# A change to a kernel

A Trainium2 kernel in raw Bass for eight cores. Each change is traced through the code before it is run; then its result is given, and at the end why.

## The inputs

From the reference program:

~~~python
D_MODEL = 1024
BATCH = 4
SEQ = 8192
DEPTH = 1
CHUNK = 64
MIX_WIDTH = D_MODEL
CONV_WIDTH = MIX_WIDTH // 2
CONV_GROUPS = 8
CONV_K = 3
GMLP_WIDTH = MIX_WIDTH - CONV_WIDTH
GMLP_HEADS = 8
GMLP_HEAD_DIM = GMLP_WIDTH // GMLP_HEADS
GMLP_BLOCK = 128
D_FF = 4 * D_MODEL
IN_PROJ = 3 * CONV_WIDTH + 2 * GMLP_WIDTH
EPS = 1e-6
kernel_name = "hybrid_conv_gmlp_parallel_block"
def setup_inputs(seed: int = 0) -> dict:
    key = jax.random.key(seed)
    ks = jax.random.split(key, 16)
    f32 = jnp.float32
    nrm = lambda k, shape, scale: (jax.random.normal(k, shape, f32) * scale)
    return {
        "x": jax.random.normal(ks[0], (BATCH, SEQ, D_MODEL), f32),
        "norm1_g": 1.0 + nrm(ks[1], (DEPTH, D_MODEL), 0.02),
        "w_in": nrm(ks[2], (DEPTH, D_MODEL, IN_PROJ), D_MODEL ** -0.5),
        "conv_w": nrm(ks[3], (DEPTH, CONV_WIDTH, CONV_K), CONV_K ** -0.5),
        "gmlp_ln_g": 1.0 + nrm(ks[4], (DEPTH, GMLP_WIDTH), 0.02),
        "gmlp_ln_b": nrm(ks[5], (DEPTH, GMLP_WIDTH), 0.02),
        "gmlp_ws": nrm(ks[6], (DEPTH, GMLP_HEADS, GMLP_BLOCK, GMLP_BLOCK), GMLP_BLOCK ** -0.5),
        "gmlp_bs": 1.0 + nrm(ks[7], (DEPTH, GMLP_HEADS, GMLP_BLOCK), 0.02),
        "out_norm_conv_g": 1.0 + nrm(ks[8], (DEPTH, CONV_WIDTH), 0.02),
        "out_norm_gmlp_g": 1.0 + nrm(ks[9], (DEPTH, GMLP_WIDTH), 0.02),
        "w_out": nrm(ks[10], (DEPTH, MIX_WIDTH, D_MODEL), MIX_WIDTH ** -0.5),
        "norm2_g": 1.0 + nrm(ks[11], (DEPTH, D_MODEL), 0.02),
        "w_up": nrm(ks[12], (DEPTH, D_MODEL, D_FF), D_MODEL ** -0.5),
        "w_down": nrm(ks[13], (DEPTH, D_FF, D_MODEL), D_FF ** -0.5),
        "final_g": 1.0 + nrm(ks[14], (D_MODEL,), 0.02),
    }
~~~

## The kernel

This version passes the check below. Parts that the changes do not touch are left out, as marked.

~~~python
import contextlib
import random
import numpy as np
import concourse.bass as bass
import concourse.mybir as mybir
from concourse.bass_utils import run_bass_kernel_spmd
F32 = mybir.dt.float32
BF16 = mybir.dt.bfloat16
F16 = mybir.dt.float16
ALU = mybir.AluOpType
AF = mybir.ActivationFunctionType
NCORES = 8
D = 1024
SEQ = 8192
BATCH = 4
TOK = SEQ * BATCH // NCORES
MT = 512
NMT = TOK // MT
NGRP = NMT // 2
EPS = 1e-6
NPRM = 52
HW = 32
KB = 1024
PG = 512
TH = 256
ENGS = ("pe", "act", "dve", "pool", "sp")
DMA_FIRST, DMA_LAT = 2.3, {"sp": 2.0, "act": 2.0, "pool": 3.5}
class Op:
    __slots__ = ("eng", "fn", "dma_key", "deps", "needs_inc", "sem", "semval", "waits", "idx", "occ", "dur",
                 "nbytes", "preds", "succs", "npred", "ready_t", "start", "finish", "key", "banks", "opens", "late",
                 "margin", "packet",
                 "fixed")
class Bank:
    def __init__(self, log):
        self.ops, self.left, self.phys = [], 0, None
        self.full, self.seeded = True, False
        log.append(self)
    def __getitem__(self, ix):
        return Late(self, lambda t: t[ix])
    def keys(self):
        return [("ps", id(self))]
class Late:
    def __init__(self, bank, fn):
        self.bank, self.fn = bank, fn
    def rearrange(self, *a, **k):
        return Late(self.bank, lambda t: self.fn(t).rearrange(*a, **k))
    def ap(self):
        return self.fn(self.bank.phys)
def real(x):
    return x.ap() if isinstance(x, Late) else x
class Queues:
    def __init__(self, rate=310e3):
        self.rate, self.t, self.work = rate, DMA_FIRST, {"sp": [], "pool": []}
    def drain(self, work, until):
        t, end = self.t, {"sp": self.t, "pool": self.t}
        a, b = work["sp"], work["pool"]
        while (a or b) and t < until:
            heads = [q[0] for q in (a, b) if q]
            total = sum(h[1] for h in heads)
            step = min(min(h[0] / h[1] for h in heads) * total / self.rate, until - t)
            t += step
            for n, q in (("sp", a), ("pool", b)):
                if q:
                    q[0][0] -= step * self.rate * q[0][1] / total
# ... lines 65 to 68 left out
    def issue(self, eng, t, nbytes, weight):
        if t > self.t:
            self.drain(self.work, t)
            self.t = t
        self.work[eng].append([float(nbytes), weight])
        return self.drain({q: [list(x) for x in w] for q, w in self.work.items()}, 1e9)[eng] + DMA_LAT[eng]
class Sched:
    def __init__(self):
        self.ops = []
        self.last_w = {}
        self.readers = {}
    def add(self, eng, fn, reads=(), writes=(), occ=0.1, dur=None, dma_key=None, nbytes=0, key=None, banks=(), margin=0.0,
            packet=1.0):
        op = Op()
        op.margin, op.packet = margin, packet
        op.eng, op.fn, op.dma_key, op.idx, op.nbytes = eng, fn, dma_key, len(self.ops), nbytes
        op.occ = occ
        op.dur = occ + 0.09 if dur is None else dur
        op.key, op.fixed = op.idx if key is None else key, key is not None
        op.banks = banks
        op.opens = None
        for b in banks:
            if not b.ops:
                op.opens = b
            b.ops.append(op)
            b.left += 1
        op.deps, op.needs_inc, op.sem, op.semval, op.waits = [], False, None, None, []
# ... lines 96 to 106 left out
        for k in reads:
            self.readers.setdefault(k, []).append(op)
        for k in writes:
            self.last_w[k] = op
            self.readers[k] = []
        deps.pop(id(op), None)
        op.deps = list(deps.values())
        self.ops.append(op)
        return op
    def schedule(self, phys, rounds=8, tries=120):
# ... lines 117 to 121 left out
        for t in range(tries + 1):
            if t:
                for o, k in best[5].items():
                    o.key = k if o.fixed else k + rnd.gauss(0, 0.3)
            for _ in range(3 if t else rounds + 1):
                for op, deps in base:
                    op.deps = deps
                    for b in op.banks:
                        b.left = len(b.ops)
                keys = {op: op.key for op, _ in base}
                order = self.place([op for op, _ in base], phys)
                if len(order) < len(base):
                    break
                est = max(o.finish for o in order)
                times = {o: (o.start, o.finish) for o in order}
                goal = sum(self.replay(order, d) for d in draws) / len(draws)
                if best is None or goal < best[0]:
                    best = (goal, order, [(o, o.deps) for o in order],
# ... lines 140 to 186 left out
        def dur(o):
            return o.dur if o.dma_key is None else o.occ + o.nbytes / dma_rate + DMA_LAT[o.eng] + 2 * o.margin
# ... lines 189 to 212 left out
    def place(self, ops, phys, lat=0.12):
# ... lines 214 to 231 left out
        while True:
            best = None
            for e in ENGS:
# ... lines 235 to 239 left out
                def ready_at(o):
                    if o.opens is None:
                        return o.ready_t
                    if len(free) <= reserve and o.idx > unopened[max(0, min(len(free), len(unopened)) - 1)]:
                        return 1e9
                    return max(o.ready_t, soon_full if o.opens.seeded else soon)
                horizon = max(t_free[e], min(ready_at(o) for o in lst))
                if horizon >= 1e9:
# ... lines 248 to 270 left out
            if op.dma_key is not None:
                op.finish = queues.issue(op.eng, st + op.occ, op.nbytes, op.packet) + op.margin
            else:
                op.finish = st + op.dur - op.occ + occ
            order.append(op)
            for b in op.banks:
                b.left -= 1
                if b.left == 0:
                    last = [o for o in b.ops if o.eng != "pe"] + [o for o in b.ops if o.eng == "pe"][-1:]
                    free.append([b.phys, max(o.finish for o in b.ops) + lat, last, b.full])
            for sc in op.succs:
                sc.npred -= 1
                sc.ready_t = max(sc.ready_t, op.finish + lat)
                if sc.npred == 0:
                    ready[sc.eng].append(sc)
        return order
    def resolve(self):
        keys = []
        for op in self.ops:
            op.waits = [d for d in op.deps if not (d.eng == "pe" and op.eng == "pe")]
            for d in op.waits:
                d.needs_inc = True
            if op.dma_key is not None:
                op.needs_inc = True
                if op.dma_key not in keys:
                    keys.append(op.dma_key)
        return keys
    def assign(self, eng_sems, dma_sems):
        cnt = {e: 0 for e in ENGS}
        dcnt = {}
        for op in self.ops:
            if op.dma_key is not None:
                dcnt[op.dma_key] = dcnt.get(op.dma_key, 0) + 16
                op.sem, op.semval = dma_sems[op.dma_key], dcnt[op.dma_key]
            elif op.needs_inc:
                cnt[op.eng] += 1
                op.sem, op.semval = eng_sems[op.eng], cnt[op.eng]
        self.final_dma = dict(dcnt)
# ... lines 309 to 325 left out
                ins.then_inc(op.sem, 1)
class Arena:
    def __init__(self, nc, base):
        self.nc, self.base = nc, base
    def buf(self, name, off, shape, dt):
        esz = 4 if dt == F32 else 2
        n = int(np.prod(shape))
        t = self.nc.alloc_sbuf_tensor_at(name, [128] + list(shape), dt, offset=self.base + off)
        return Buf(t, off, n * esz // (shape[0] if len(shape) > 1 else 1))
class Buf:
    def __init__(self, t, off, stride):
        self.t, self.off, self.stride = t, off, stride
    def __getitem__(self, ix):
        return self.t[ix]
    def keys(self, i=0, n=1):
        a = self.off + i * self.stride
        b = self.off + (i + n) * self.stride
        return [("sb", p) for p in range(a // PG, (b + PG - 1) // PG)]
    def cols(self, i, n, lo, hi):
        return [("sb", p) for j in range(i, i + n) for p in
                range((self.off + j * self.stride + lo) // PG, (self.off + j * self.stride + hi + PG - 1) // PG)]
def build_program():
    nc = bass.Bass("TRN2", target_bir_lowering=False)
    S = Sched()
    def din(name, shape):
        return nc.dram_tensor(name, shape, F32, kind="ExternalInput").ap()
    xT = din("xT", [NMT, 128, 8 * MT])
    xq = din("xq", [NMT, 128, 4, 4 * TH])
    xh = din("xh", [128, 8, HW])
    prm_d = din("prm", [128, NPRM])
    bsf_d = din("bsf", [128, 4, 128])
    wst_d = din("wst", [128, 8, 128])
    win_d = din("win", [5, 2, 128, 2048])
    wo_d = din("wo", [2, 128, 4 * 1024])
    wup_d = din("wup", [16, 128, 2048])
    wdn_d = din("wdn", [16, 128, 2048])
    oT = nc.dram_tensor("oT", [NMT, 128, 8 * MT], F32, kind="ExternalOutput").ap()
    x1_d = nc.dram_tensor("x1_s", [NMT, 128, 8 * MT], F32, kind="Internal").ap()
    es = contextlib.ExitStack()
    with es:
        base = (nc.sbuf_base + 1023) // 1024 * 1024
        ar = Arena(nc, base)
        PS = [es.enter_context(nc.psum_tensor(f"PS{i}", [128, MT], F32)) for i in range(8)]
        PRM = ar.buf("PRM", 0, [NPRM], F32)
        ONESD = ar.buf("ONESD", 256, [128], BF16)
        ONESE = ar.buf("ONESE", 512, [128], BF16)
        ONE1 = ar.buf("ONE1", 768, [64], F16)
        SMALL = ar.buf("SMALL", 1 * KB, [64], F32)
        IDN = ar.buf("IDN", 1280, [2, 128], F16)
        BIAS = ar.buf("BIAS", 2 * KB, [4, 128], F32)
        WST = ar.buf("WST", 4 * KB, [8, 128], F16)
        BIASK = BIAS.keys(0, 4)
        EPST = SMALL[:, 0:1]
        LNS, LNR, WMEAN, MSV = SMALL[:, 4:8], SMALL[:, 8:12], SMALL[:, 16:24], SMALL[:, 24:28]
        EPS2T = SMALL[:, 1:2]
        o = 6
        WV, WC, WX, WU, WB = [ar.buf(f"WIN{i}", (o + 14 * i) * KB, [7, 4, TH], F16) for i in range(5)]
        WIN = [WV, WU, WC, WX, WB]
        HD = ar.buf("HD", (o + 70) * KB, [4, 4, TH], F16)
        HR = [ar.buf("HR0", (o + 152) * KB, [4, 4, TH], F16), ar.buf("HR1", (o + 78) * KB, [4, 4, TH], F16)]
        WO = ar.buf("WO", (o + 86) * KB, [7, 4, MT], F16)
        YN = ar.buf("YN", (o + 114) * KB, [7, 4, TH], F16)
        Z = ar.buf("Z", (o + 128) * KB, [4, 640], F32)
        YA = ar.buf("YA", (o + 138) * KB, [4, MT], F32)
        VH = ar.buf("VH", (o + 146) * KB, [4, MT], F16)
        RSX = ar.buf("RSX", (o + 150) * KB, [MT], F32)
        V = ar.buf("V", (o + 160) * KB, [4, MT], F32)
        XQ = ar.buf("XQ", (o + 160) * KB, [4, 4, TH], BF16)
        YB = ar.buf("YB", (o + 168) * KB, [4, MT], F32)
        OB = [ar.buf(f"OB{i}", (o + 176 + 8 * i) * KB, [4, MT], F32) for i in range(2)]
        T = ar.buf("T", (o + 192) * KB, [4, TH], F32)
        DUMP = [ar.buf(f"DUMP{i}", (o + 192 + i) * KB, [MT], BF16) for i in range(2)]
        SQ = ar.buf("SQ", (o + 192) * KB, [4, MT], BF16)
        RSY = ar.buf("RSY", (o + 196) * KB, [MT], F32)
        MSB = [ar.buf(f"MSB{i}", (o + 198 + i) * KB, [MT], BF16) for i in range(2)]
        H2 = ar.buf("H2", o * KB, [7, 4, MT], F16)
        RING = [ar.buf(f"RING{i}", (o + 28 + 7 * i) * KB, [7, 4, 128], F16) for i in range(6)]
        A2 = ar.buf("A2", (o + 70) * KB, [8, 7, MT], BF16)
        SN = [ar.buf(f"SN{i}", (o + 132 + 6 * i) * KB, [3, MT], F32) for i in range(3)]
        SN4 = ar.buf("SN4", (o + 150) * KB, [MT], F32)
        RS2 = [ar.buf(f"RS2{i}", (o + 126 + 2 * i) * KB, [MT], F32) for i in range(3)]
        XS = [ar.buf(f"XS{i}", (o + 152 + 4 * i) * KB, [2, MT], F32) for i in range(2)]
        FSQ = [ar.buf(f"FSQ{i}", (o + a) * KB, [2, MT], BF16) for i, a in enumerate((160, 162, 152, 154))]
        RSL = [ar.buf(f"RSL{i}", (o + 164 + 2 * i) * KB, [MT], F32) for i in range(2)]
        EM = [ar.buf(f"EM{i}", (2 + i) * KB, [MT], BF16) for i in range(4)]
        R = [ar.buf("RA", (o + 168) * KB, [8, MT], F32), ar.buf("RB", (o + 184) * KB, [8, MT], F32)]
        assert base + (o + 200) * KB <= nc.sbuf_top
        XH = YB[:, 0, 0:8 * HW].rearrange("p (k j) -> p k j", k=8)
        RSH = YB[:, 1, 0:HW]
        CH = YB[:, 2, 0:4 * HW].rearrange("p (c j) -> p c j", c=4)
        ZH = YB[:, 3, 0:4 * HW].rearrange("p (c j) -> p c j", c=4)
        HQ = [ar.buf("HQ0", (o + 138) * KB, [8, HW], BF16), ar.buf("HQ1", (o + 139) * KB, [8, HW], F16)]
        SQH, HH = HQ[0][:, :, :], HQ[1][:, :, :]
        WSB = [ar.buf(f"WSB{i}", (o + 176 + 2 * i) * KB, [MT], F32) for i in range(3)]
        BSF = WSB[2][:, :].rearrange("p (c i) -> p c i", c=4)
        WSF = [WSB[i][:, :].rearrange("p (h i) -> p h i", h=4) for i in range(2)]
        G1, G2, GF, GCONV, GGM, GLN, BLN, CW = 0, 8, 16, 24, 28, 32, 36, 40
        CONST, ONES = [("const",)], [("const0",)]
        def pcol(b, k):
            return PRM[:, b + k:b + k + 1]
        rot = {}
        def nxt(name, n):
            v = rot.get(name, 0)
            rot[name] = (v + 1) % n
            return v
        banks = []
        def bank8(full=True):
            b = Bank(banks)
            b.full = full
            return b
        def pe(bank, mms, reads):
            def fn(e):
                ins = None
                for (o_, l, r, st, sp) in mms:
                    ins = e.matmul(real(o_), lhsT=l, rhs=r, start=st, stop=sp, skip_group_check=True)
                return ins
            occ = sum(max(r.shape[-1], 64) for (_o, _l, r, _s, _p) in mms) / 2370.0
            S.add("pe", fn, reads=reads, writes=bank.keys(), occ=occ, dur=occ + 0.2, banks=[bank])
        def act(out, in_, func, reads, writes, n=MT, **kw):
            aps = sum(1 for v in kw.values() if not isinstance(v, (int, float)))
            S.add("act", lambda e: e.activation(out=real(out), in_=real(in_), func=func, **kw), reads=reads,
                  writes=writes, occ=(n / 1.2 + 100 + 70 * aps) / 1000, dur=(n / 1.2 + 290 + 70 * aps) / 1000,
                  banks=[v.bank for v in (in_, out) if isinstance(v, Late)])
        def fork(src, dst):
            dst.seeded = True
            act(dst[:, :], src[:, :], AF.Identity, src.keys(), dst.keys())
        def dve(fn, reads, writes, n=MT, rate=1, src=None):
            S.add("dve", fn, reads=reads, writes=writes, occ=(n / rate + 90) / 960,
                  dur=(n / rate + 237) / 960, banks=[src.bank] if isinstance(src, Late) else [])
        def tt(out, in0, in1, op, reads, writes, n=MT, rate=1):
            dve(lambda e: e.tensor_tensor(out=out, in0=real(in0), in1=in1, op=op), reads, writes, n, rate, in0)
        def stt(out, in0, scalar, in1, op0, op1, reads, writes, n=MT):
            dve(lambda e: e.scalar_tensor_tensor(out=out, in0=real(in0), scalar=scalar, in1=in1, op0=op0, op1=op1),
                reads, writes, n + 53, 1, in0)
        def scale(ap, col, keys, n):
            dve(lambda e: e.tensor_scalar(out=ap, in0=ap, scalar1=col, scalar2=None, op0=ALU.mult), keys + CONST,
                keys, n, 4)
        def dma(eng, out, in_, reads, writes, dkey, nbytes, key=None, margin=0.5, packet=1.0, **kw):
            S.add(eng, lambda e: e.dma_start(out=out, in_=in_, **kw), reads=reads, writes=writes, dma_key=dkey,
                  nbytes=nbytes, occ=0.6 if eng == "sp" else 1.0, key=key, margin=margin, packet=packet)
        def rstd(out_ap, bank, n, writes, power=-0.5, eps=EPST):
            act(out_ap, bank[:, 0:n], AF.Ln, bank.keys() + ONES, writes, n=n, bias=eps, scale=1.0)
            act(out_ap, out_ap, AF.Exp, writes, writes, n=n, scale=power)
        def halve(q, n):
            h = n // 2
            tt(q[:, 0:h, :], q[:, 0:h, :], q[:, h:n, :], ALU.add, q.keys(0, n), q.keys(0, h), n=h * MT, rate=2)
        def stats(src, q, ones, extra):
            bank = bank8()
            for j in (0, 2):
                act(q[:, j:j + 2, :], src[:, j:j + 2, :], AF.Square, src.keys(j, 2), q.keys(j, 2), n=2 * MT)
            halve(q, 4)
            pe(bank, [(bank[:, :], ones[:, :], v, j == 0, j == 2) for j, v in enumerate((q[:, 0, :], q[:, 1, :], extra[:, :]))],
               q.keys(0, 2) + extra.keys() + ONES)
            return bank
        def first(n=[-1000]):
            n[0] += 1
            return n[0]
        def load_x(m, chain=None, n=2):
            for j in range(0, 4, n):
                after = [] if chain is None else chain[-3]
                landed = [("landed", "x", m, j)]
                dma("pool", HR[m % 2][:, j:j + n, :, :], xq[m, :, j:j + n, :].rearrange("p q (k t) -> p q k t", k=4),
                    after, HR[m % 2].keys(j, n) + landed, ("xl", m % 2, j), 4 * 128 * 1024 * n,
                    key=first() if m < 2 else None, margin=0.5 if m < 2 else 2.0, packet=1.7)
                if chain is not None:
                    chain.append(landed)
        QUAD = ((3, 2), (4, 1))
        def h_sums(m):
            v = HR[m % 2]
            tt(HD[:, 0:2, :, :], v[:, 0:2, :, :], v[:, 1:3, :, :], ALU.subtract, v.keys(0, 3), HD.keys(0, 2), n=8 * TH,
               rate=2)
            tt(HD[:, 2, :, :], HD[:, 1, :, :], v[:, 0, :, :], ALU.subtract, HD.keys(1) + v.keys(0), HD.keys(2), n=4 * TH,
               rate=2)
            tt(HD[:, 3, :, :], v[:, 3, :, :], HD[:, 2, :, :], ALU.add, HD.keys(2) + v.keys(3), HD.keys(3), n=4 * TH,
               rate=2)
        def form(m, b):
            h, i = (HD, (0, 2, 5, 6).index(b)) if b in (0, 2, 5, 6) else (HR[m % 2], b - 1)
            return h[:, i, :, :], h.keys(i)
# ... lines 504 to 518 left out
        def halo():
            act(SQH, XH, AF.Square, YB.keys(0), HQ[0].keys(), n=256)
            bank = bank8(False)
            pe(bank, [(bank[:, 0:HW], ONESD[:, :], SQH[:, k, :], k == 0, k == 7) for k in range(8)],
               HQ[0].keys() + ONES)
            rstd(RSH, bank, HW, YB.keys(1))
            tt(HH, XH, RSH.unsqueeze(1).broadcast_to([128, 8, HW]), ALU.mult, YB.keys(0, 2), HQ[1].keys(), n=8 * HW)
        WQ = ((0, 3), (1, 2))
        def halo_part(w, read):
            bank = bank8(False)
            pe(bank, [(bank[:, HW * c:HW * (c + 1)], w[:, WQ[k // 4][c // 2], k % 4, 128 * (c % 2):128 * (c % 2) + 128],
                       HH[:, k, :], k == 0, k == 7) for c in range(4) for k in range(8)], HQ[1].keys() + w.keys(0, 4))
            read(bank[:, 0:4 * HW].rearrange("p (c j) -> p c j", c=4), bank)
        def halo_c():
            halo_part(WC, lambda v, b: act(CH, v, AF.Identity, b.keys(), YB.keys(2), n=4 * HW))
        def halo_x():
            halo_part(WX, lambda v, b: tt(ZH, v, CH, ALU.mult, b.keys() + YB.keys(2), YB.keys(3), n=4 * HW))
            dve(lambda e: e.tensor_copy(out=Z[:, :, 126:128], in_=ZH[:, :, HW - 2:HW]), YB.keys(3),
                [k for c in range(4) for k in Z.cols(c, 1, 504, 512)], n=8)
        def quad(b, i, h, off=0):
            lo = off + TH * h
            return b[:, 2 * i:2 * i + 2, lo:lo + TH], b.cols(2 * i, 2, 4 * lo, 4 * (lo + TH))
        def two(bank):
            return bank[:, :].rearrange("p (u t) -> p u t", u=2)
        def copy(dst, bank):
            act(dst[0], two(bank), AF.Identity, bank.keys(), dst[1])
        def plus(dst, bank):
            tt(dst[0], two(bank), dst[0], ALU.add, bank.keys() + dst[1], dst[1])
        def times(dst, bank):
            tt(dst[0], two(bank), dst[0], ALU.mult, bank.keys() + dst[1], dst[1])
# ... lines 549 to 564 left out
        def tprod(m, w):
            def prod(bank, p, first, last):
                a, b = p
                h, hk = form(m, b)
                pe(bank, [(bank[:, TH * u:TH * (u + 1)], w[:, a, k, 128 * u:128 * (u + 1)], h[:, k, :],
                           first and u == 0 and k == 0, last and k == 3) for u in range(2) for k in range(4)],
                   hk + w.keys(a))
            return prod
        def plain(w, evac):
            for oc in range(4):
                bank = bank8()
                for kk in range(2):
                    for h in range(2):
                        q, i = WQ[kk][oc // 2], QUAD[kk][h] - 1
                        pe(bank, [(bank[:, TH * h:TH * (h + 1)], w[:, q, k, 128 * (oc % 2):128 * (oc % 2) + 128],
                                   HR[0][:, i, k, :], kk == 0 and h == 0 and k == 0, kk == 1 and k == 3) for k in range(4)],
                           HR[0].keys(i) + w.keys(q))
                evac(oc, bank)
        def plain_v():
            for t in range(4):
                bank = bank8()
                for kk in range(2):
                    i, u = QUAD[kk][t // 2] - 1, 128 * (t % 2)
                    w, wk = ((WV[:, 0:4:3, :, :], WV.keys(0) + WV.keys(3)), (WV[:, 1:3, :, :], WV.keys(1, 2)))[kk]
                    pe(bank, [(bank[:, :], HR[0][:, i, k, u:u + 128], w[:, :, k, :], kk == 0 and k == 0, kk == 1 and k == 3)
                              for k in range(4)], HR[0].keys(i) + wk)
                act(V[:, t, :], bank[:, :], AF.Identity, bank.keys(), V.keys(t))
        def stage_v(m):
            def vprod(bank, p, first, last):
                a, b = p
                h, hk = form(m, b)
                pe(bank, [(bank[:, TH * u:TH * (u + 1)], h[:, k, 128 * u:128 * (u + 1)], WV[:, a, k, :],
                           first and u == 0 and k == 0, last and k == 3) for u in range(2) for k in range(4)],
                   hk + WV.keys(a))
            def vq(i, h):
                return V[:, 2 * h:2 * h + 2, TH * i:TH * (i + 1)], V.cols(2 * h, 2, 4 * TH * i, 4 * TH * (i + 1))
            if m:
                unit(vprod, lambda b: copy(vq(0, 0), b), lambda b: copy(vq(1, 0), b),
                     vq(0, 1), vq(1, 1))
            else:
                plain_v()
            for hh in range(2):
# ... lines 607 to 616 left out
        def gated(m, w, y):
            if m == 0:
                o_ = 128 if y is Z else 0
                plain(w, lambda c, b: tt(y[:, c, o_:o_ + MT], b[:, :], y[:, c, o_:o_ + MT], ALU.mult,
                                         b.keys() + y.cols(c, 1, 4 * o_, 4 * o_ + 2048),
                                         y.cols(c, 1, 4 * o_, 4 * o_ + 2048)))
                return
            t1, t2 = (T[:, 0:2, :], T.keys(0, 2)), (T[:, 2:4, :], T.keys(2, 2))
            off = 128 if y is Z else 0
            unit(tprod(m, w), lambda b: times(quad(y, 0, 0, off), b), lambda b: times(quad(y, 1, 0, off), b), t1, t2)
            v = y[:, :, off + TH:off + 2 * TH]
            k = y.cols(0, 4, 4 * (off + TH), 4 * (off + 2 * TH))
            tt(v, T[:, :, :], v, ALU.mult, T.keys(0, 4) + k, k, n=2 * MT)
        def stage_c(m):
            if m == 0:
                return plain(WC, lambda c, b: act(Z[:, c, 128:640], b[:, :], AF.Identity, b.keys(),
                                                  Z.cols(c, 1, 512, 2560)))
            unit(tprod(m, WC), lambda b: copy(quad(Z, 0, 0, 128), b), lambda b: copy(quad(Z, 1, 0, 128), b),
                 quad(Z, 0, 1, 128), quad(Z, 1, 1, 128))
        def stage_x(m):
# ... lines 637 to 647 left out
            act(Z[:, :, 126:128], Z[:, :, 638:640], AF.Identity, [k for c in range(4) for k in Z.cols(c, 1, 2552, 2560)],
                [k for c in range(4) for k in Z.cols(c, 1, 504, 512)], n=8)
        def stage_s(m):
            for c in range(4):
                bS = bank8()
                pe(bS, [(bS[64 * hh:64 * hh + 64, t * 128:(t + 1) * 128],
                         VH[:, t, (2 * c + hh) * 64:(2 * c + hh + 1) * 64], WST[:, 2 * c + hh, :], t == 0, True)
                        for t in range(4) for hh in range(2)], VH.keys(0, 4) + WST.keys(0, 8))
                bias_b = BIAS[:, c, :].unsqueeze(1).broadcast_to([128, 4, 128])
                stt(YB[:, c, :].rearrange("p (t i) -> p t i", t=4), bS[:, :].rearrange("p (t i) -> p t i", t=4),
                    pcol(GLN, c), bias_b, ALU.mult, ALU.add, bS.keys() + BIASK + CONST, YB.keys(c))
        def y_norm(m, src, quads):
            rstd(RSY[:, :], stats(src, SQ, ONESE, MSB[m % 2]), MT, RSY.keys(), eps=EPS2T)
            for i, q in enumerate(quads):
                ts = slice(i * TH, (i + 1) * TH)
                tt(YN[:, q, :, :], src[:, :, ts], RSY[:, ts].unsqueeze(1).broadcast_to([128, 4, TH]), ALU.mult,
                   src.keys(0, 4) + RSY.keys(), YN.keys(q), n=2 * MT)
        def y_norms(m):
            y_norm(m, YA, QUAD[0])
            y_norm(m, YB, QUAD[1])
            tsum(lambda i, j, d: YN[:, i:j:d, :, :], lambda j: YN.keys(j), 2 * MT)
        def out_proj(m):
            for dc in (0, 2):
                def prod(bank, p, first, last):
                    a, b = p
                    pe(bank, [(bank[:, TH * u:TH * (u + 1)], WO[:, a, k, (dc + u) * 128:(dc + u + 1) * 128],
                               YN[:, b, k, :], first and u == 0 and k == 0, last and k == 3)
                              for u in range(2) for k in range(4)],
                       YN.keys(b) + WO.keys(a))
                ob = OB[dc // 2]
                unit(prod, lambda b: copy(quad(ob, 0, 0), b), lambda b: copy(quad(ob, 1, 0), b), quad(ob, 0, 1),
                     quad(ob, 1, 1))
                for i, j in enumerate((dc // 2, dc // 2 + 2)):
                    rows = ob[:, 2 * i:2 * i + 2, :]
                    def part(a):
                        return a[m, :, 2 * MT * j:2 * MT * (j + 1)].rearrange("p (k t) -> p k t", k=2)
                    dma("pool", rows, part(xT), ob.keys(2 * i, 2), ob.keys(2 * i, 2), ("xa", j), 4 * 128 * 2 * MT,
                        accum_op=ALU.add)
                    dma("sp", part(x1_d), rows, ob.keys(2 * i, 2), [("x1", m, j)], ("xs", j), 4 * 128 * 2 * MT)
        def wsum(p, n):
            tt(p[:, 4, :, :], p[:, 3, :, :], p[:, 2, :, :], ALU.add, p.keys(2, 2), p.keys(4), n=4 * n, rate=2)
            tt(p[:, 3:6:2, :, :], p[:, 0:1, :, :].broadcast_to([128, 2, 4, n]), p[:, 3:5, :, :], ALU.subtract,
               p.keys(0) + p.keys(3, 2), p.keys(3) + p.keys(5), n=8 * n, rate=2)
            tt(p[:, 6, :, :], p[:, 1, :, :], p[:, 5, :, :], ALU.add, p.keys(1) + p.keys(5), p.keys(6), n=4 * n, rate=2)
        def wsum_pe(w):
            for slot, terms in ((4, (3, 2)), (5, (0, -3, -2)), (6, (1, 0, -3, -2)), (3, (0, -3))):
                for hf in (0, 2):
                    bank = bank8()
                    pe(bank, [(bank[:, :], IDN[:, int(t < 0), :], w[:, abs(t), hf:hf + 2, :], i == 0, i == len(terms) - 1)
                              for i, t in enumerate(terms)],
                       [x for t in terms for x in w.keys(abs(t))] + [("idn", 0), ("idn", 1)])
                    act(w[:, slot, hf:hf + 2, :], bank[:, :].rearrange("p (k n) -> p k n", k=2), AF.Identity, bank.keys(),
                        w.keys(slot))
        P1, P2, P3, P4, P5, P6, P7 = (0, 3), (1, 4), (6, 1), (2, 6), (4, 2), (5, 5), (3, 0)
        RG = len(RING)
        def wslot():
            return nxt("ring", RG)
        def load_w(n):
            s, i = wslot(), plan[n]
            p = RING[s]
            dma("pool", p[:, 0:4, :, :], (wup_d if i < 16 else wdn_d)[i % 16].rearrange("p (a k n) -> p a k n", a=4, k=4),
                [], p.keys(0, 4), ("wl", s), 4 * 128 * 2048, margin=3.0, packet=1.7)
            wsum(p, 128)
            return s
        def tsum(v, kf, n, done=[]):
            tt(v(0, 3, 2), v(1, 3, 1), v(2, 4, 1), ALU.subtract, kf(1) + kf(2) + kf(3), kf(0) + kf(2), n=2 * n, rate=2)
            tt(v(5, 6, 1), v(2, 3, 1), v(1, 2, 1), ALU.subtract, kf(1) + kf(2), kf(5), n=n, rate=2)
            tt(v(6, 7, 1), v(4, 5, 1), v(5, 6, 1), ALU.add, kf(4) + kf(5), kf(6) + done, n=n, rate=2)
        def h2_part(g, h):
            m, ms, bank = 2 * g + h, RSL[h], bank8()
            for j in range(4):
                i = nxt("xs", 2)
                xs, f = XS[i], FSQ[min(j, 1)]
                src = x1_d[m, :, 2 * MT * j:2 * MT * (j + 1)].rearrange("p (k t) -> p k t", k=2)
                dma("sp", xs[:, :, :], src, [("x1", m, j)], xs.keys(0, 2), ("xsl", i), 4 * 128 * 2 * MT, margin=4.0)
                for k in (2 * j, 2 * j + 1):
                    q = QUAD[k // 4][h]
                    act(H2[:, q, k % 4, :], xs[:, k % 2, :], AF.Identity, xs.keys(k % 2) + CONST, h2k(q, k % 4),
                        scale=pcol(G2, k))
                act(f[:, :, :], xs[:, :, :], AF.Square, xs.keys(0, 2), f.keys(0, 2), n=2 * MT)
                halve(f, 2)
                if j in (1, 2):
                    tt(FSQ[0][:, 0, :], FSQ[0][:, 0, :], f[:, 0, :], ALU.add, FSQ[0].keys(0) + f.keys(0), FSQ[0].keys(0),
                       rate=2)
                if j >= 2:
                    f = FSQ[j - 2]
                    pe(bank, [(bank[:, :], ONESD[:, :], f[:, 0, :], j == 2, j == 3)], f.keys(0) + CONST)
            act(ms[:, :], bank[:, :], AF.Identity, bank.keys() + CONST, ms.keys(), bias=EPST)
        def h2_stage(g):
            h2_part(g, 0)
            h2_part(g, 1)
            h2_sums()
        def h2_sums():
            tsum(lambda i, j, d: H2[:, i:j:d, :, :], h2k, 4 * MT)
        def h2k(q, k=None):
            a = H2.off + q * 4 * KB + (0 if k is None else k * KB)
            return [("sb", p) for p in range(a // PG, (a + (4 * KB if k is None else KB)) // PG)]
        def a2k(q, j):
            a = A2.off + (q * 7 + j) * KB
            return [("sb", p) for p in range(a // PG, (a + KB) // PG)]
        def load_r(g, o_, pace=[]):
            for h in range(2):
                m = 2 * g + h
                dma("sp", R[h][:, o_::4, :], x1_d[m].rearrange("p (k t) -> p k t", k=8)[:, o_::4, :],
                    [("x1", m, o_ // 2), ("x1", m, 2 + o_ // 2)] + pace, R[h].keys(o_) + R[h].keys(o_ + 4), ("rl", h, o_),
                    4 * 128 * 2 * MT, margin=4.0)
                if o_ == 0:
                    em = EM[2 * (g % 2) + h]
                    act(em[:, :], RSL[h][:, :], AF.Square, RSL[h].keys(), em.keys(), scale=(8.0 * EPS) ** 0.5)
                k = R[h].keys(o_) + R[h].keys(o_ + 4)
                tt(R[h][:, o_::4, :], R[h][:, o_::4, :], RSL[h][:, :].unsqueeze(1).broadcast_to([128, 2, MT]), ALU.mult,
                   k + RSL[h].keys(), k, n=2 * MT)
        def banks_acd():
            return bank8(), bank8(), bank8()
        def up_unit(q, s):
            bA, bC, bD = banks_acd()
            w = RING[s]
            def prod(bank, p, first, last):
                a, b = p
                pe(bank, [(bank[:, :], w[:, a, k, :], H2[:, b, k, :], first and k == 0, last and k == 3)
                          for k in range(4)], h2k(b) + w.keys(a))
            A, C, Dk = bA.keys(), bC.keys(), bD.keys()
            sn = SN[nxt("sn", 3)]
            def add(i, bank):
                tt(sn[:, i, :], bank[:, :], sn[:, i, :], ALU.add, bank.keys() + sn.keys(i), sn.keys(i))
            def snap(i, bank):
                act(sn[:, i, :], bank[:, :], AF.Identity, bank.keys(), sn.keys(i))
# ... lines 775 to 790 left out
            stt(A2[:, q, 1:3, :], sn[:, 0:2, :], 0.0, sn[:, 0:2, :], ALU.max, ALU.mult, sn.keys(0, 2),
                a2k(q, 1) + a2k(q, 2), n=2 * MT)
            tsum(lambda i, j, d: A2[:, q, i:j:d, :], lambda j: a2k(q, j), MT, [("up", q)])
        def winograd(prod, add, d1):
            bA, bC, bD = banks_acd()
# ... lines 796 to 810 left out
        def down_unit(o_, s0, s1):
            def prod(bank, p, first, last):
                a, b = p
                for hf, s in enumerate((s0, s1)):
                    w = RING[s]
                    pe(bank, [(bank[:, :], w[:, a, k, :], A2[:, 4 * hf + k, b, :], first and hf == 0 and k == 0,
                               last and hf == 1 and k == 3) for k in range(4)],
                       [x for k in range(4) for x in a2k(4 * hf + k, b)] + w.keys(a))
            def addr(h, d_, bank):
                tt(R[h][:, d_, :], bank[:, :], R[h][:, d_, :], ALU.add, bank.keys() + R[h].keys(d_),
                   R[h].keys(d_))
            winograd(prod, addr, o_)
        def final(g):
            rss = []
            for h in range(2):
                b, rs = R[h], RS2[nxt("rs", 3)]
                rss.append(rs)
                sq = FSQ if g < NGRP - 1 or h == 0 else FSQ[2:]
                bank, em = bank8(), EM[2 * (g % 2) + h]
                pe(bank, [(bank[:, :], ONESD[:, :], em[:, :], True, False)], em.keys() + CONST)
                for j in range(4):
# ... lines 832 to 837 left out
                    if j >= 2:
                        f = sq[j - 2]
                        pe(bank, [(bank[:, :], ONESD[:, :], f[:, 0, :], False, j == 3)], f.keys(0) + CONST)
                    if g == NGRP - 1:
                        for k in (j, j + 4):
                            act(b[:, k, :], b[:, k, :], AF.Identity, b.keys(k) + CONST, b.keys(k), scale=pcol(GF, k))
                rstd(rs[:, :], bank, MT, rs.keys(), eps=0.0)
            def piece(j, after):
                for h in range(2):
                    b, rs, m = R[h], rss[h], 2 * g + h
                    bk = b.keys(j) + b.keys(j + 4)
                    if g == NGRP - 1:
                        tt(b[:, j::4, :], b[:, j::4, :], rs[:, :].unsqueeze(1).broadcast_to([128, 2, MT]), ALU.mult,
                           bk + rs.keys(), bk, n=2 * MT)
                    else:
                        for k in (j, j + 4):
                            stt(b[:, k, :], b[:, k, :], pcol(GF, k), rs[:, :], ALU.mult, ALU.mult,
                                b.keys(k) + rs.keys() + CONST + after, b.keys(k))
                    dma("sp", oT[m].rearrange("p (k t) -> p k t", k=8)[:, j::4, :],
                        b[:, j::4, :], bk, [("out", m, j)], ("os", h, j), 4 * 128 * 2 * MT)
            return piece
        dma("sp", XH, xh, [], YB.keys(0), ("misc", 4), 128 * KB, key=first())
        dma("sp", PRM[:, :], prm_d, [], [("prm",)], ("misc", 0), 4 * 128 * NPRM, key=first())
        gate = [[], [], []]
        load_x(0, gate, 1)
        def wload(dst, src, keys, name, nbytes):
            landed = [("landed",) + name]
            dma("pool", dst, src, gate[-3], keys + landed, ("w",) + name, nbytes, key=first(),
                packet=1.7)
            gate.append(landed)
        def consts(e):
            e.memset(ONESD[:, :], 1.0 / D)
            e.memset(ONESE[:, :], 1.0 / 512.0)
            e.memset(ONE1[:, :], 1.0)
            e.memset(EPS2T, EPS * EPS)
            e.memset(IDN[:, 0, :], 1.0)
            e.memset(IDN[:, 1, :], -1.0)
            return e.memset(EPST, EPS)
        S.add("dve", consts, writes=[("const0",)], occ=0.6)
        for i in range(2):
            S.add("pool", lambda e, i=i: e.affine_select(out=IDN[:, i, :], in_=IDN[:, i, :], pattern=[[-1, 128]],
                                                         compare_op=ALU.is_equal, fill=0.0, base=0, channel_multiplier=1),
                  reads=[("const0",)], writes=[("idn", i)], occ=0.4)
# ... lines 881 to 886 left out
        x_stats(0)
        def load_w_in(kind, half):
            w = WIN[kind]
            v = (w[:, 0:4:3, :, :], w[:, 1:3, :, :])[half]
            keys = (w.keys(0) + w.keys(3), w.keys(1, 2))[half]
            wload(v, win_d[kind, half].rearrange("p (a k n) -> p a k n", a=2, k=4), keys, ("in", kind, half), 1024 * KB)
            if kind:
                for k in range(4):
                    scale(v[:, :, k, :], pcol(G1, 4 * half + k), keys, MT)
        def mean_v():
            ks = list(range(8))
            def rows(k):
                return (WV[:, 0:4:3, k, :], WV.keys(0) + WV.keys(3)) if k < 4 else (WV[:, 1:3, k - 4, :], WV.keys(1, 2))
            for k in ks:
                act(DUMP[k % 2][:, :].rearrange("p (a n) -> p a n", a=2), rows(k)[0], AF.Identity, rows(k)[1],
                    DUMP[k % 2].keys() + [("wm", k)], n=MT + 170, accum_out=WMEAN[:, k:k + 1])
            dve(lambda e: e.tensor_scalar(out=WMEAN, in0=WMEAN, scalar1=-1.0 / 512.0, scalar2=None, op0=ALU.mult),
                [("wm", k) for k in ks], [("wm", k) for k in ks], n=8)
            for k in ks:
                dve(lambda e, k=k: e.tensor_scalar(out=rows(k)[0], in0=rows(k)[0], scalar1=WMEAN[:, k:k + 1],
                                                   scalar2=pcol(G1, k), op0=ALU.add, op1=ALU.mult),
                    rows(k)[1] + [("wm", k)] + CONST, rows(k)[1], n=MT, rate=4)
        def load_kind(kind):
            load_w_in(kind, 0)
            load_w_in(kind, 1)
            if not kind:
                mean_v()
        def bias():
            for h in range(2):
                dve(lambda e, h=h: e.tensor_copy(out=WST[:, 4 * h:4 * h + 4, :], in_=WSF[h]), WSB[h].keys(),
                    WST.keys(4 * h, 4))
            dve(lambda e: e.memset(WST[64:128, :, 0:64], 0.0), WST.keys(0, 8), WST.keys(0, 8))
            bank = bank8(False)
            pe(bank, [(bank[64 * hh:64 * hh + 64, c * 128:(c + 1) * 128], ONE1[:, :], WST[:, 2 * c + hh, :], True, True)
                      for c in range(4) for hh in range(2)], WST.keys(0, 8) + CONST)
            tt(BIAS[:, :, :], bank[:, :].rearrange("p (c i) -> p c i", c=4),
               PRM[:, BLN:BLN + 4].unsqueeze(2).broadcast_to([128, 4, 128]), ALU.mult, bank.keys() + CONST, BIASK)
            tt(BIAS[:, :, :], BIAS[:, :, :], BSF, ALU.add, BIASK + WSB[2].keys(), BIASK)
        slots = []
        plan = [i for g in range(NGRP) for p in range(2) for i in
                [8 * p + q for q in range(8)] + [16 + 8 * p + q for q in range(8)]]
        pos = {"n": 0}
        def use(n):
            return [slots.pop(0) for _ in range(n)]
        def refill(n):
            for _ in range(n):
                if pos["n"] < len(plan):
                    slots.append(load_w(pos["n"]))
                    pos["n"] += 1
        def up(q):
            (s,) = use(1)
            up_unit(q, s)
            refill(1)
        for m in range(NMT):
            last = m + 1 == NMT
            if m == 0:
                load_kind(2)
                halo_c()
                stage_c(m)
                wsum_pe(WC)
                load_kind(3)
                halo_x()
                stage_x(m)
                wsum_pe(WX)
                load_kind(0)
                stage_v(m)
                wsum_pe(WV)
                after = gate[-3]
                for i, (dst, src) in enumerate(((WSF[0], wst_d[:, 0:4, :]), (WSF[1], wst_d[:, 4:8, :]), (BSF, bsf_d))):
                    dma("sp", dst, src, after, WSB[i].keys(), ("misc", i + 1), 256 * KB, key=first())
                load_kind(1)
                bias()
                load_kind(4)
                load_x(1, gate)
                for i, kk, mm in ((0, 0, 0), (1, 1, 0), (2, 1, 1), (3, 0, 1)):
                    wload(WO[:, i, :, :], wo_d[kk].rearrange("p (k n) -> p k n", k=4)[:, :, MT * mm:MT * (mm + 1)],
                          WO.keys(i), ("o", i), 1024 * KB)
            else:
                stage_v(m)
                y_norms(m - 1)
                stage_c(m)
            if not last:
                if m:
                    load_x(m + 1)
            else:
                h2_part(0, 0)
            if m:
                stage_x(m)
            stage_s(m)
            if m == 0:
                gated(m, WU, YB)
                wsum(WU, TH)
                gated(m, WB, YA)
                wsum(WB, TH)
                h_sums(1)
                x_stats(1)
                for i, kk in enumerate((0, 1, 1, 0)):
                    for k in range(4):
                        scale(WO[:, i, k, :], pcol(GCONV, 4 * kk + k), WO.keys(i), MT)
                wsum(WO, MT)
                continue
            if not last:
                x_stats(m + 1)
            if last:
                h2_part(0, 1)
                h2_sums()
                refill(2)
            gated(m, WU, YB)
            if last:
                refill(2)
            gated(m, WB, YA)
            if last:
                refill(2)
            out_proj(m - 1)
            if not last:
                h_sums(m + 1)
        y_norms(NMT - 1)
        out_proj(NMT - 1)
        piece = None
        for g in range(NGRP):
            for p in range(2):
                for q in range(8):
                    up(q)
                    if p == 0 and q % 2:
                        if piece is not None:
                            piece(q // 2, [("up", (1, 3, 5, 7)[q // 2])])
                        if g > 0:
                            load_r(g, q // 2)
                        else:
                            for o_ in ((0, 1), (2,), (3,))[q // 2 - 1]:
                                load_r(g, o_, [("up", q - 2)])
                if p == 1 and g + 1 < NGRP:
                    h2_stage(g + 1)
                for o_ in range(4):
                    sa, sb_ = use(2)
                    down_unit(o_, sa, sb_)
                    refill(2)
            piece = final(g)
        for j in range(4):
            piece(j, [])
        S.schedule(PS)
        dma_keys = S.resolve()
        eng_sems = {e_: es.enter_context(nc.semaphore(f"sem_{e_}")) for e_ in ENGS}
        dma_sems = {k: es.enter_context(nc.semaphore("dma_" + "_".join(str(x) for x in k))) for k in dma_keys}
        S.assign(eng_sems, dma_sems)
        block = es.enter_context(nc.Block())
        @block.tensor
        def _(e):
            S.emit("pe", e)
        @block.scalar
        def _(e):
            S.emit("act", e)
        @block.vector
        def _(e):
            S.emit("dve", e)
        @block.gpsimd
        def _(e):
            S.emit("pool", e)
        @block.sync
        def _(e):
            S.emit("sp", e)
            for k in dma_sems:
                if k[0] == "os":
                    e.wait_ge(dma_sems[k], S.final_dma[k])
    return nc
_CACHE = {}
def _host_inputs(inp):
# ... lines 1054 to 1056 left out
    def cols(v, n):
        return f(v).reshape(n, 128).T
# ... lines 1059 to 1091 left out
    for c in range(NCORES):
# ... lines 1093 to 1098 left out
        m = dict(shared)
        m["xT"] = np.ascontiguousarray(xc.reshape(NMT, MT, 8, 128).transpose(0, 3, 2, 1)).reshape(NMT, 128, 8 * MT)
        m["xq"] = np.ascontiguousarray(m["xT"].reshape(NMT, 128, 2, 4, 2, TH).transpose(0, 1, 2, 4, 3, 5)
                                       [:, :, [1, 0, 0, 1], [1, 1, 0, 0]]).reshape(NMT, 128, 4, 4 * TH)
        m["xh"] = np.ascontiguousarray(xh.T.reshape(8, 128, HW).transpose(1, 0, 2))
        maps.append(m)
    return maps
def kernel(**inputs):
    if "nc" not in _CACHE:
        _CACHE["nc"] = build_program()
    nc = _CACHE["nc"]
    maps = _host_inputs(inputs)
    res = run_bass_kernel_spmd(nc, maps, core_ids=list(range(NCORES)))
    out = np.empty((BATCH, SEQ, D), np.float32)
    for c in range(NCORES):
        b, half = c // 2, c % 2
        o = np.asarray(res.results[c]["oT"]).reshape(NMT, 128, 8, MT)
        out[b, half * TOK:(half + 1) * TOK, :] = o.transpose(0, 3, 2, 1).reshape(TOK, D)
    return out
~~~

## The check

Each version is built for the chip and then run in the instruction-level simulator with its race detector on. The run must end, and the outputs must be finite and agree with the reference within bounds. A version can fail by a data race, a semaphore race, a deadlock, NaN or inf, wrong values, a read of memory that it has not written, or a refusal by the build. The simulator fills memory that was never written with NaN and refuses most reads of bytes that still belong to an earlier tile.

## Change 1, to the kernel above

~~~diff
--- before.py
+++ after.py
@@ -21,6 +21,8 @@
 NPRM = 52
 HW = 32
 KB = 1024
+LAZY = NMT - 2
+RAW = 8
 PG = 512
 TH = 256
 ENGS = ("pe", "act", "dve", "pool", "sp")
@@ -359,6 +361,7 @@
     wo_d = din("wo", [2, 128, 4 * 1024])
     wup_d = din("wup", [16, 128, 2048])
     wdn_d = din("wdn", [16, 128, 2048])
+    w16_d = nc.dram_tensor("w16", [32, 128, 2048], F16, kind="Internal").ap()
     oT = nc.dram_tensor("oT", [NMT, 128, 8 * MT], F32, kind="ExternalOutput").ap()
     x1_d = nc.dram_tensor("x1_s", [NMT, 128, 8 * MT], F32, kind="Internal").ap()
     es = contextlib.ExitStack()
@@ -681,9 +684,14 @@
                     rows = ob[:, 2 * i:2 * i + 2, :]
                     def part(a):
                         return a[m, :, 2 * MT * j:2 * MT * (j + 1)].rearrange("p (k t) -> p k t", k=2)
-                    dma("pool", rows, part(xT), ob.keys(2 * i, 2), ob.keys(2 * i, 2), ("xa", j), 4 * 128 * 2 * MT,
-                        accum_op=ALU.add)
+                    if m < LAZY:
+                        dma("pool", rows, part(xT), ob.keys(2 * i, 2), ob.keys(2 * i, 2), ("xa", j), 8 * 128 * 2 * MT,
+                            accum_op=ALU.add)
                     dma("sp", part(x1_d), rows, ob.keys(2 * i, 2), [("x1", m, j)], ("xs", j), 4 * 128 * 2 * MT)
+        def residual(m, j, pace):
+            cs = slice(2 * MT * j, 2 * MT * (j + 1))
+            dma("pool", x1_d[m, :, cs], xT[m, :, cs], [("x1", m, j)] + pace, [("x1", m, j)], ("xr", j),
+                12 * 128 * 2 * MT, margin=4.0, accum_op=ALU.add)
         def wsum(p, n):
             tt(p[:, 4, :, :], p[:, 3, :, :], p[:, 2, :, :], ALU.add, p.keys(2, 2), p.keys(4), n=4 * n, rate=2)
             tt(p[:, 3:6:2, :, :], p[:, 0:1, :, :].broadcast_to([128, 2, 4, n]), p[:, 3:5, :, :], ALU.subtract,
@@ -705,8 +713,15 @@
         def load_w(n):
             s, i = wslot(), plan[n]
             p = RING[s]
-            dma("pool", p[:, 0:4, :, :], (wup_d if i < 16 else wdn_d)[i % 16].rearrange("p (a k n) -> p a k n", a=4, k=4),
-                [], p.keys(0, 4), ("wl", s), 4 * 128 * 2048, margin=3.0, packet=1.7)
+            copy = w16_d[i].rearrange("p (a k n) -> p a k n", a=4, k=4)
+            if n >= len(plan) // NGRP and i in saved:
+                dma("sp", p[:, 0:4, :, :], copy, [("w16", i)], p.keys(0, 4), ("wh", s), 2 * 128 * 2048, margin=3.0)
+            else:
+                dma("pool", p[:, 0:4, :, :], (wup_d if i < 16 else wdn_d)[i % 16].rearrange("p (a k n) -> p a k n", a=4, k=4),
+                    [], p.keys(0, 4), ("wl", s), 4 * 128 * 2048, margin=3.0, packet=1.7)
+                if RAW <= n < len(plan) // NGRP:
+                    saved.append(i)
+                    dma("sp", copy, p[:, 0:4, :, :], p.keys(0, 4), [("w16", i)], ("ws", s), 2 * 128 * 2048, margin=3.0)
             wsum(p, 128)
             return s
         def tsum(v, kf, n, done=[]):
@@ -922,7 +937,7 @@
             tt(BIAS[:, :, :], bank[:, :].rearrange("p (c i) -> p c i", c=4),
                PRM[:, BLN:BLN + 4].unsqueeze(2).broadcast_to([128, 4, 128]), ALU.mult, bank.keys() + CONST, BIASK)
             tt(BIAS[:, :, :], BIAS[:, :, :], BSF, ALU.add, BIASK + WSB[2].keys(), BIASK)
-        slots = []
+        slots, saved = [], []
         plan = [i for g in range(NGRP) for p in range(2) for i in
                 [8 * p + q for q in range(8)] + [16 + 8 * p + q for q in range(8)]]
         pos = {"n": 0}
@@ -1007,6 +1022,8 @@
             for p in range(2):
                 for q in range(8):
                     up(q)
+                    if g == 1 and p == 1:
+                        residual(LAZY + q // 4, q % 4, [("up", q)])
                     if p == 0 and q % 2:
                         if piece is not None:
                             piece(q // 2, [("up", (1, 3, 5, 7)[q // 2])])
~~~

### Trace

**Step 1. The hunks.**
- `LAZY = NMT - 2`, `RAW = 8`: TOK = 4096, NMT = 8, NGRP = 4, so LAZY = 6.
- `w16_d`: internal DRAM, [32,128,2048] F16.
- `out_proj`: the accumulate of `xT` into OB stays only for m < 6. The `x1_d` store stays.
- `residual`: a new pool DMA, `xT` into `x1_d`, DRAM to DRAM, accumulating, semaphore keys `("xr", j)`.
- `load_w`: saves raw weights to `w16_d` (`("ws", s)`) and later reloads from there on SP (`("wh", s)`).
- `saved` list.
- Main loop: eight `residual` calls in g = 1, p = 1.

**Step 2. Names and constants.** NMT is set above `LAZY`. `saved` is bound before the first `refill`. Inside `load_w`, `copy` is a local that hides the helper only there. These close.

**Step 3. Does m = 6 or 7 get read before its residual?** For m = 6, 7 `out_proj` now stores the bare projection and writes `("x1", m, j)`. The readers are `h2_part(3, h)`, called from `h2_stage(3)` at g = 2, p = 1, and `load_r(3, ...)` at g = 3. The residuals are added at g = 1, p = 1: q = 0..3 gives (6, 0..3) and q = 4..7 gives (7, 0..3). Each reads and writes `[("x1", m, j)]`, so it follows the store and precedes both readers in program order under the same key. `load_r` names j = o_//2 and 2 + o_//2, which are the pieces holding columns o_ and o_+4. Group 0 reads m = 0, 1 only. Values close: projection plus x, once.

**Step 4. Is the new accumulate legal?** It is issued from pool, F32 to F32, in rows of 1024 elements, with distinct destination elements. The Trainium skill's DMA page ties accumulation to the GpSimd queue, and speaks of accumulating DMAs into HBM as well as SBUF. Its warning is another access to the same bytes in flight. The store comes before through `("x1", m, j)`, and the readers come after through the same key. This closes.

**Step 5. The saved weights.** The plan has 128 entries and len // NGRP = 32. For n = 0..7 (i = 0..7) the load is on pool and nothing is saved. For n = 8, i = 16: the pool load writes slots 0..3 of the ring entry, then the SP store reads `p.keys(0, 4)`, and then `wsum` writes slots 3..6. `wsum` overwrites slot 3, but the store is a registered reader of that key, so the write must wait and raw data is saved. At n = 31, i = 31 the save is the last. At n = 32..39, i = 0..7 are not in `saved`, so pool loads them. At n = 40, i = 16 is found, and SP reads `copy` after `("w16", 16)`. Every w16 row read was written in group 0. The store and reload are both F16, so no cast is asked of SP. This closes.

**Step 6. Are the new weight semaphores each one DMA in flight?** `("wh", s)` always overwrites ring entry s, so the next one follows the readers of the former, and those followed its landing. `("ws", s)` reads ring entry s; the next load into s must wait for that read, and the next `ws` on s waits for that load. Successive DMAs on either key are ordered by their buffer.

**Step 7. Is the same true of `("xr", j)`?** For j = 0 two DMAs use the key: residual(6, 0) at q = 0 and residual(7, 0) at q = 4. Their keys:
- first: reads `("x1",6,0)`, `("up",0)`; writes `("x1",6,0)`;
- second: reads `("x1",7,0)`, `("up",4)`; writes `("x1",7,0)`.

No key is shared. Could `("up", 4)` imply the first has landed? It is written by the last `tsum` operation of up(4), which depends on ring weights, H2, SN and A2, none of which residual(6, 0) writes. The next writer of `("up", 0)` is at g = 2, and does wait for residual(6, 0), but that is after up(4) of g = 1. So the keys give no path from the first DMA's completion to the second's issue.

**Step 8. Does the shared pool queue order them?** Pool issues in order, but issue is not completion. The skill's DMA page says that two DMAs through the same engine are not ordered in completion, and that with two DMAs in flight on one semaphore, a threshold can be reached by the later one's early increments. It asks for one semaphore per in-flight slot.

**Step 9. Who waits, and at what value?** `assign` gives +16 per DMA on a key: taking the two in program order, residual(6, 0) gets 16 and residual(7, 0) gets 32. The `xsl` load in `h2_part(3, 0)` at j = 0 depends on the first and so waits for 16. Eight increments from each DMA meet that, while part of `x1_d[6]` still lacks x. The same holds for j = 1, 2, 3. By time the gap is four up units, so the values would most likely be right in practice; the ordering is still absent.

**Step 10. Does the older code have this on other keys?** `("xa", j)` and `("xs", j)` pass through OB, `("rl", h, o_)` and `("os", h, j)` through R, `("xsl", i)` through XS, `("wl", s)` through the ring, `("xl", ...)` through HR. Each successor must overwrite or refill the buffer that its predecessor used. `xr` is the only reused key with no on-chip buffer behind it. The unprinted part of `add` could tie DMAs of equal key together, and `schedule` touches deps too; those lines are left out, and no printed line does so.

**Step 11. Remaining places.** The semaphore total grows by 16 (6 + 6 + 4) over fewer than a hundred, below the 256 on the core, of which some are reserved. SBUF does not grow. `x1_d` pieces are disjoint across j. No wait cycle appears: residuals wait on earlier operations only.

**Step 12. Weighing.** Data order, shapes, legality and values close. The one open fault is `("xr", j)`: two unordered DMAs raise one semaphore, and a wait for 16 can be met by a mixture. That is a semaphore race on ordering grounds, whatever the timing. The doubt is whether unseen builder lines serialise equal keys, or whether the detector counts one queue as ordered. The forecast is a semaphore race.

Verdict before the run: it fails with a semaphore race (chance of passing: 27 in 100).

### Result

The version failed with a semaphore race.

~~~text
SemaphoreRace: SP (I-14839) waits for semaphore $174 dma_xr_0 >= 16, which can be met by Pool (I-14387) (incremented it to 16) and also by Pool (I-14399) (incremented it to 32): on hardware the wait may pass after either.
~~~

## Trying a fix

Step 9 already found this: `$174 dma_xr_0` is key `("xr", 0)`, SP's wait for 16 belongs to a reader of `x1_d[6]`, and Pool's I-14387 and I-14399 are residual(6, 0) and residual(7, 0). Each transfer needs its own semaphore; a completion wait would hold Pool.

~~~diff
--- before.py
+++ after.py
@@ -691,5 +691,5 @@
         def residual(m, j, pace):
             cs = slice(2 * MT * j, 2 * MT * (j + 1))
-            dma("pool", x1_d[m, :, cs], xT[m, :, cs], [("x1", m, j)] + pace, [("x1", m, j)], ("xr", j),
+            dma("pool", x1_d[m, :, cs], xT[m, :, cs], [("x1", m, j)] + pace, [("x1", m, j)], ("xr", m, j),
                 12 * 128 * 2 * MT, margin=4.0, accum_op=ALU.add)
         def wsum(p, n):
~~~

With `("xr", m, j)` each of the eight residual transfers raises its own semaphore once, to 16, so no other transfer can meet a reader's wait. The printed keys give 4 more DMA semaphores, 82 with the engine ones, below the 256 on the core, of which some are reserved. The stores, saved weights and reloads are ordered by their buffers. A different fault hidden behind this first message, such as in the DRAM accumulate or its values, is the remaining risk, and a small one. Chance of passing: 88 in 100.

The patched version passed the check.

The pass confirms that `("xr", m, j)` removes the race and that no second fault stood behind it under this check. It cures the fault with four more semaphores and adds no wait, so the residual transfers may still overlap. That the count of 16 is the one for `x1_d[6]` assumes that the left-out scheduling lines keep residual(6, 0) first. The patched version was not run on a chip. No other printed key needs the same edit.

## Why change 1 failed

The rule is in the Trainium skill's DMA page: the engines finish independently, so two DMAs in flight on one semaphore can mix their increments, and each in-flight slot needs its own.

Before the change, the successor on each reused key either overwrote a buffer that its predecessor had used or, if it was a store, read that buffer after its refill. By that page a chip could read part of `x1_d[6]` without x; this was not run.

The trace in hindsight. The forecast was right. Steps 7 to 9 decided it, and they hold: no shared data key, no completion order on the queue, and a wait for 16 that increments of both transfers can meet.

Step 10 is loose where it says that each successor overwrites or refills the buffer: on `xs` and `os` the successor is a store, which must wait for the refill and then reads.

Step 9's remark that the values "would most likely be right in practice" is a timing guess. Step 5's write-after-read order rests on the left-out part of `add`.

The failing run settles the doubts of steps 10 and 12: the builder does not serialise equal keys here, and the detector does not count the increments of these two DMAs on `dma_xr_0` as ordered by their sharing one pool queue. The patched version passed with only the key changed, which also bears out what steps 3 to 6 and 11 closed, as far as this check reaches.

To carry over. When a change adds DMAs under a reused semaphore key, check that each one is ordered after the previous DMA on that key has landed, or after every wait that counts only the earlier ones. DMAs that go DRAM to DRAM have no on-chip buffer to force this. Where neither order holds, add one or give each DMA its own semaphore.
